# A change to a kernel

A Trainium2 kernel in raw Bass. Each change is traced through the code before it is run; then its result is given, and at the end why.

## The inputs

From the reference program:

~~~python
D_MODEL = 1024
BATCH = 1
SEQ = 1024
DEPTH = 1
HEAD_DIM = 64
NSA_HEADS = 8
NSA_KV_HEADS = 2
NSA_GROUP = NSA_HEADS // NSA_KV_HEADS
CMP_LEN = 32
CMP_STRIDE = 16
CMP_HIDDEN = 256
SEL_BLOCK = 64
SEL_TOPN = 16
NSA_WINDOW = 512
SEL_QBLK = 64
FORCE_SCORE = 1e4
DIL_PAIRS = ((128, 1), (512, 4), (2048, 16))
N_DIL_GROUPS = 3
DIL_HEADS_PER_GROUP = 4
DIL_HEADS = N_DIL_GROUPS * DIL_HEADS_PER_GROUP
QBLK = 128
NUM_BUCKETS = 32
REL_MAX_DIST = 2048
N_BIAS_HEADS = NSA_HEADS + DIL_HEADS
N_EXPERT_GROUPS = 4
EXPERTS_PER_GROUP = 8
N_EXPERTS = N_EXPERT_GROUPS * EXPERTS_PER_GROUP
TOPK_IN_GROUP = 2
D_EXPERT = 512
MOE_ROW_BLOCK = 256
RMS_EPS = 1e-6
NSA_Q_W = NSA_HEADS * HEAD_DIM
NSA_KV_W = 3 * 2 * NSA_KV_HEADS * HEAD_DIM
NSA_GATE_W = 3 * NSA_HEADS
DIL_QKV_W = 3 * DIL_HEADS * HEAD_DIM
MERGE_W = 2 * D_MODEL
IN_W = NSA_Q_W + NSA_KV_W + NSA_GATE_W + DIL_QKV_W + MERGE_W
NSA_OUT_W = NSA_HEADS * HEAD_DIM
DIL_OUT_W = DIL_HEADS_PER_GROUP * HEAD_DIM
def setup_inputs(seed: int = 0) -> dict:
    key = jax.random.key(seed)
    ks = jax.random.split(key, 24)
    def nrm(k, shape, s):
        return jax.random.normal(k, shape, jnp.float32) * s
    return {
        "x": nrm(ks[0], (BATCH, SEQ, D_MODEL), 1.0),
        "c": nrm(ks[1], (BATCH, D_MODEL), 1.0),
        "rel_bias": nrm(ks[2], (NUM_BUCKETS, N_BIAS_HEADS), 0.2),
        "ada_w": nrm(ks[3], (DEPTH, D_MODEL, 6 * D_MODEL), D_MODEL ** -0.5),
        "ada_b": nrm(ks[4], (DEPTH, 6 * D_MODEL), 0.01),
        "norm1": 1.0 + nrm(ks[5], (DEPTH, D_MODEL), 0.02),
        "norm2": 1.0 + nrm(ks[6], (DEPTH, D_MODEL), 0.02),
        "w_in": nrm(ks[7], (DEPTH, D_MODEL, IN_W), D_MODEL ** -0.5),
        "cmp_pos": nrm(ks[8], (DEPTH, 2, CMP_LEN, HEAD_DIM), 0.1),
        "cmp_w1": nrm(ks[9], (DEPTH, 2, CMP_LEN * HEAD_DIM, CMP_HIDDEN), (CMP_LEN * HEAD_DIM) ** -0.5),
        "cmp_w2": nrm(ks[10], (DEPTH, 2, CMP_HIDDEN, HEAD_DIM), CMP_HIDDEN ** -0.5),
        "w_up_nsa": nrm(ks[11], (DEPTH, NSA_OUT_W, D_MODEL), NSA_OUT_W ** -0.5),
        "w_up_dil": nrm(ks[12], (DEPTH, DIL_OUT_W, D_MODEL), DIL_OUT_W ** -0.5),
        "w_o": nrm(ks[13], (DEPTH, D_MODEL, D_MODEL), D_MODEL ** -0.5),
        "router_wg": nrm(ks[14], (DEPTH, D_MODEL, N_EXPERT_GROUPS), D_MODEL ** -0.5),
        "router_bg": nrm(ks[15], (DEPTH, N_EXPERT_GROUPS), 0.01),
        "router_we": nrm(ks[16], (DEPTH, D_MODEL, N_EXPERTS), D_MODEL ** -0.5),
        "router_be": nrm(ks[17], (DEPTH, N_EXPERTS), 0.01),
        "exp_w1": nrm(ks[18], (DEPTH, N_EXPERTS, D_MODEL, D_EXPERT), D_MODEL ** -0.5),
        "exp_w3": nrm(ks[19], (DEPTH, N_EXPERTS, D_MODEL, D_EXPERT), D_MODEL ** -0.5),
        "exp_w2": nrm(ks[20], (DEPTH, N_EXPERTS, D_EXPERT, D_MODEL), D_EXPERT ** -0.5),
        "norm_f": 1.0 + nrm(ks[21], (D_MODEL,), 0.02),
    }
def setup_inputs(seed=0):
    import zlib
    import numpy as np
    out = dict(_drawn_inputs(seed))
    spreads = {}
    factors = {'norm1': 2.962,
     'router_bg': 60.8,
     'router_be': 13.49,
     'norm_f': 7.519,
     'norm2': 2.945,
     'cmp_pos': 3.398}
    for name, (base, spread) in spreads.items():
        noise = np.random.default_rng([zlib.crc32(name.encode()), seed]).standard_normal(out[name].shape)
        drawn = base * np.exp(spread * noise) if base else spread * noise
        out[name] = __import__('jax').numpy.asarray(drawn.astype(out[name].dtype))
    for name, factor in factors.items():
        out[name] = (out[name] * factor).astype(out[name].dtype)
    return out
~~~

## The kernel

This version passes the check below. Parts that the changes do not touch are left out, as marked.

~~~python
from contextlib import ExitStack
import numpy as np
import concourse.bass as bass
from concourse import mybir
ALU = mybir.AluOpType
ACT = mybir.ActivationFunctionType
F32 = mybir.dt.float32
I32 = mybir.dt.int32
U32 = mybir.dt.uint32
AX = mybir.AxisListType.X
P = 128
BANK = 512
D = 1024
KD = D // P
S = 1024
NT = S // P
DH = 64
NSA_H, NSA_KV = 8, 2
DIL_G, DIL_H = 3, 4
# ... lines 20 to 23 left out
CMP_LEN, CMP_STRIDE, CMP_HID = 32, 16, 256
NC = (S - CMP_LEN) // CMP_STRIDE + 1
LP = CMP_LEN // 2
DIL = ((128, 1), (512, 4), (2048, 16))
NG, EPG, NE = 4, 8, 32
DE = 512
KE = DE // P
# ... lines 31 to 45 left out
R_Q, R_CK, R_CV, R_SK, R_WK, R_DQ = 0, 512, 640, 768, 896, 1024
# ... lines 47 to 57 left out
K_W = 705
# ... lines 59 to 62 left out
def shape_constants():
    small = np.zeros((P, K_W), np.float32)
# ... lines 65 to 105 left out
    def inc(self, instruction):
        instruction.then_inc(self.sem, 1)
        self.n += 1
        return self.n
    def wait(self, engine):
        engine.wait_ge(self.sem, self.n)
class Core:
# ... lines 113 to 118 left out
        self.psum = ctx.enter_context(nc.psum_tensor("psum", [P, 8, BANK], F32))
# ... lines 120 to 134 left out
        self.d_xn = dram("d_xn", (S, D))
        self.d_sum = dram("d_sum", (S, D))
        self.d_mod = dram("d_mod", (2, D))
    def sbuf(self, ctx, name, shape, dt=F32):
        return ctx.enter_context(self.nc.sbuf_tensor("sb_" + name, shape, dt))
# ... lines 140 to 147 left out
    def clear_semaphores(self, numbers):
        with self.nc.Block() as block:
            @block.gpsimd
            def _(pool):
                first = min(numbers)
                while first <= max(numbers):
# ... lines 154 to 156 left out
                    pool.sem_clear(range(first, last + 1))
                    first = min([n for n in numbers if n > last], default=last + 1)
def idle_products(pe, k, bank, n):
    for _ in range(n):
# ... lines 161 to 416 left out
def stage_projections(k, hT, vS, vD, gates, room, kc, vc, spare, ahead):
    nc = k.nc
    with ExitStack() as mem:
# ... lines 420 to 464 left out
        bank = lambda g, i: (7 * g + i) % 8
# ... lines 466 to 494 left out
        def _(pool):
# ... lines 496 to 501 left out
            for kv in range(2):
                pool.wait_ge(s_store[kv], 16 * (CMP_PAIR + 1))
                src = k.d_qk[R_CK + P * kv:R_CK + P * (kv + 1), :].rearrange("(h d) t -> d h t", d=DH)
                pool.dma_start(kT2[0:DH, kv], src).then_inc(s_kT, 16)
                pool.dma_start(kT2[DH:P, kv, :, 0:S - 1], src[:, :, 1:S]).then_inc(s_kT, 16)
            pool.wait_ge(s_kT, 64)
            for kv in range(2):
                for lp in range(LP):
                    src = kT2[:, kv, :, 2 * lp:2 * lp + CMP_STRIDE * (NC - 1) + 1:CMP_STRIDE]
                    dst = blk[:, kv, lp, :].rearrange("p (h c) -> p h c", h=NSA_KV)
                    col = 72 + LP * kv + lp
                    pool.tensor_scalar(dst, src, k.vecT[:, col:col + 1], None, ALU.add).then_inc(s_blk, 1)
# ... lines 514 to 519 left out
        def _(act):
            for g, (col, col2, row, scale) in enumerate(pairs):
# ... lines 522 to 524 left out
                act.activation(m1, k.psum[:, bank(g, M1), :], ACT.Copy, scale=scale).then_inc(s_m1, 1)
# ... lines 526 to 733 left out
        return next(s for s, mine in enumerate(self.chunks) if mine[-1][0] >= c)
    def of(self, s, engine):
        return [(c, part) for c, part in self.chunks[s] if self.engine[c] == engine]
def stage_nsa(k, vS, gates, kc, vc, o_nsa, q, ahead, turned):
    assert S // 64 <= 16
    nc = k.nc
    with ExitStack() as mem:
# ... lines 741 to 752 left out
        small = sb("small", [P, 2, 3, 6])
# ... lines 754 to 758 left out
        CMP, SEL, WIN = 0, 1, 2
        order = lambda i: range(NT) if i % 2 == 0 else reversed(range(NT))
# ... lines 761 to 763 left out
        width = lambda t, kind: NC if kind == CMP else P * ntiles(t, kind)
# ... lines 765 to 768 left out
        before = [sum(2 * len(kinds) for _, _, kinds in steps[:s]) for s in range(NS + 1)]
# ... lines 770 to 773 left out
        def bias(s, n, x):
            i, t, kinds = steps[s]
# ... lines 776 to 792 left out
        def _(pe):
            pe.wait_ge(s_keys, 64)
            for s in range(NS + 2):
                if s < NS:
                    i, t, kinds = steps[s]
# ... lines 798 to 816 left out
                if 0 <= v < NS:
                    kinds = steps[v][2]
# ... lines 819 to 828 left out
                if 0 <= v < NS:
                    i, t, kinds = steps[v]
                    if v % 2 == 0 and v >= 2:
                        pe.wait_ge(s_fin, v // 2)
                    for c, part in turns.chunks[v]:
                        pe.wait_ge(s_copied[turns.engine[c]], turns.count[c])
                        for pos, (x, n, j) in enumerate(part):
                            kind = kinds[n]
# ... lines 837 to 846 left out
        def _(act):
# ... lines 848 to 853 left out
            for s in range(NS + 1):
                mine = turns.of(s - 1, 0) if s >= 1 else []
                if s < NS:
                    i, t, kinds = steps[s]
# ... lines 858 to 869 left out
        def _(dve):
            dve.wait_ge(s_clear, 4)
            for s in range(NS + 3):
# ... lines 873 to 891 left out
                if s < NS:
                    i, t, kinds = steps[s]
                    if s % (2 * NT) == 0:
                        dve.wait_ge(s_b[i % 2], 96 * (i // 2 + 1))
                    for x in range(2):
                        for n, kind in enumerate(kinds):
                            no, w, off = soft_no(s, n, x), width(t, kind), offset(t, kind)
                            dve.wait_ge(s_scores, score_no(s, len(kinds) - 1, x))
# ... lines 900 to 902 left out
                            src = k.psum[:, 2 * x:2 * x + 2, :].rearrange("p a b -> p (a b)")[:, off:off + w]
# ... lines 904 to 926 left out
def stage_dilated(k, vD, spare, turned, hold):
    nc = k.nc
    with ExitStack() as mem:
# ... lines 930 to 949 left out
        def ntiles(s, m):
            n, slot = steps[s]
# ... lines 952 to 955 left out
        def score_keys(s, m, half):
            n, slot = steps[s]
            slot = slot + m
# ... lines 959 to 1001 left out
        def _(pe):
            for s in range(NS + 2):
                if s < NS:
                    n, slot = steps[s]
# ... lines 1006 to 1028 left out
                if 0 <= v < NS:
                    n, slot = steps[v]
# ... lines 1031 to 1046 left out
        def _(act):
# ... lines 1048 to 1053 left out
            for s in range(NS + 1):
                mine = turns.of(s - 1, 0) if s >= 1 else []
                if s < NS:
                    n, slot = steps[s]
# ... lines 1058 to 1068 left out
        def _(dve):
            for s in range(NS + 3):
                v = s - 3
                if 0 <= v:
                    n, slot = steps[v]
# ... lines 1074 to 1077 left out
                if s < NS:
                    n, slot = steps[s]
                    if slot == 0:
                        dve.wait_ge(s_in[n] if n else k.s_set0, 48)
                    for x in range(2):
                        for m in range(2):
# ... lines 1084 to 1088 left out
                            dve.tensor_tensor_reduce(probs[s % 3][x][:, 2 * P * m:2 * P * m + w],
                                                     k.psum[:, 2 * (s % 2) + x, 2 * P * m:2 * P * m + w],
                                                     score_bias(s, m, x), -1.0, FLOOR, ALU.add, ALU.min,
                                                     stage[n][:, slot + m, x, DH + 1:DH + 2]).then_inc(s_biased, 1)
# ... lines 1093 to 1098 left out
class Hold:
    def __init__(self, k, ctx):
        self.all = k.front[:, 6 * S:6 * S + 2 * 2 * KD * P + 2 * 6 * P]
        W, N = 2 * KD * P, 4 * P
        self.wm = [self.all[:, W * s:W * (s + 1)].rearrange("p (g k c) -> p g k c", g=2, k=KD) for s in range(2)]
        self.wn = [self.all[:, 2 * W + N * s:2 * W + N * (s + 1)].rearrange("p (k c) -> p k c", k=4) for s in range(2)]
        first = 2 * W + 2 * N
# ... lines 1106 to 1119 left out
def stage_merge(k, hT, oT, o_nsa, room, mT, g1row, g2row, w_o, hold, s_wo):
    nc = k.nc
    with ExitStack() as mem:
        k.stage = mem
        sb = lambda n, s, d=F32: k.sbuf(mem, "g_" + n, s, d)
        HB, HK = BANK // 2, KD // 2
# ... lines 1126 to 1156 left out
        bank = lambda c, i: (7 * c + i) % 4
# ... lines 1158 to 1188 left out
        def _(dve):
# ... lines 1190 to 1205 left out
            def add(c, i, dst, src):
                dve.wait_ge(s_done, done(c, i))
                dve.tensor_tensor(dst, k.psum[:, bank(c, i), :], src, ALU.add).then_inc(s_used, 1)
# ... lines 1209 to 1229 left out
            def join_group(g):
                wide = w[:, g].unsqueeze(3).to_broadcast([P, NT, DIL_H, DH])
# ... lines 1232 to 1332 left out
        def _(act):
# ... lines 1334 to 1339 left out
            for c in range(KD):
# ... lines 1341 to 1343 left out
                act.copy(m1, k.psum[:, bank(c, M1), :]).then_inc(s_m1, 1)
# ... lines 1345 to 1352 left out
        def _(pe):
            def turn(ns):
                for n in ns:
# ... lines 1356 to 1360 left out
                    for q in range(4):
                        t = 4 * tg + q
                        src = o_nsa[:, t, c * P:(c + 1) * P] if c < 4 else \
                            o_dil[:, t].rearrange("p h d -> p (h d)")[:, (c - 4) * P:(c - 3) * P]
                        mm = pe.transpose(k.psum[:, 4 + n % 4, q * P:(q + 1) * P], src, k.ident)
                    mm.then_inc(s_tr, 1)
            def product(c, i, wt, x):
# ... lines 1368 to 1371 left out
                for kk in range(HK):
                    mm = pe.matmul(k.psum[:, bank(c, i), :], wt[:, kk, :], x[:, kk, :], start=(kk == 0), stop=(kk == HK - 1))
                mm.then_inc(s_done, 1)
            def ups(c, half):
                t = slice(half * BANK, (half + 1) * BANK)
# ... lines 1377 to 1401 left out
            for c in range(KD + 1):
# ... lines 1403 to 1420 left out
                    product(c, M7, sums[:, 2], tok[2])
                if c >= 1:
                    ups(c - 1, 1)
                if c < KD:
                    pe.wait_ge(s_tok, 4)
# ... lines 1426 to 1432 stand in the diff
RING = 10
SPARE = RING - 2
# ... lines 1435 to 1446 stand in the diff
    with ExitStack() as mem:
        k.stage = mem
        sb = lambda n, s, d=F32: k.sbuf(mem, "h_" + n, s, d)
        xn = [room[:, i * D:(i + 1) * D] for i in range(2)]
        x2T = [room[:, (2 + i) * D:(3 + i) * D].rearrange("p (k t) -> p k t", k=KD) for i in range(2)]
        tmp = [room[:, 4 * D + i * BANK:4 * D + (i + 1) * BANK] for i in range(2)]
        HK, NPAIR = KD // 2, NT // 2
# ... lines 1454 to 1456 left out
        wide = lambda at: k.front[:, at:at + HK * BANK].rearrange("p (k n) -> p k n", k=HK)
        t1, t2 = wide(2 * 4 * D), wide(2 * 4 * D + HK * BANK)
# ... lines 1459 to 1467 left out
        bank = lambda u, i: (7 * u + i) % 4
# ... lines 1469 to 1473 left out
        small = room[:, 6 * D:]
# ... lines 1475 to 1477 left out
        def scratch(*shape):
            n = 1
            for d in shape:
                n *= d
            flat = small[:, at[0]:at[0] + n]
            at[0] += n
            assert at[0] <= small.shape[1]
            names = " ".join(f"a{i}" for i in range(len(shape)))
            sizes = {f"a{i}": d for i, d in enumerate(shape)}
            return flat.rearrange(f"p ({names}) -> p {names}", **sizes) if len(shape) > 1 else flat
        wrs = scratch(KD, NG + NE)
        rbs = scratch(NG + NE)
        logits = scratch(NT, NG + NE)
        gmax, se, pg, gm_, dv, ev, es, er = (scratch(NT) for _ in range(8))
        dl, el, eq, cand, one, gmask = (scratch(NT, NG) for _ in range(6))
        lem = scratch(NT, NE)
        top = scratch(NT, 8)
        ef = scratch(NT, 2)
        both = scratch(NT + 1, NE)
        key, diag, above, hotr = (scratch(NE) for _ in range(4))
        ssa, ssb, part, var, std, rstd = (scratch(NT) for _ in range(6))
# ... lines 1499 to 1516 left out
        def _(sp):
# ... lines 1518 to 1520 left out
            for i, w in enumerate((k.exp_w1, k.exp_w3)):
                sp.dma_start(*expert_matrix(w, slice(0, 1), k.front[:, 4 * D * i:4 * D * (i + 1)], False)
# ... lines 1523 to 1530 left out
            for p, t in enumerate(TILE):
                sp.wait_ge(s_x, max(added(p, 0), added(p, 1)))
                sp.dma_start(k.d_sum[t * P:(t + 1) * P, :], x2[:, t, :]).then_inc(s_sum if t else s_sum0, 16)
                sp.wait_ge(s_xn, p + 1)
                sp.dma_start(k.d_xn[t * P:(t + 1) * P, :], xn[p % 2]).then_inc(s_store[p % 2], 16)
            sp.wait_ge(s_done, done(NPAIR - 1, M3))
            sp.dma_start(*expert_matrix(k.exp_w2, slice(0, 1), k.front[:, 4 * D * 2:4 * D * 3], True)).then_inc(k.s_first[2], 16)
# ... lines 1538 to 1647 left out
        def _(dve):
            const = lambda c, n: k.const[:, c:c + n]
            v = Count(s_v)
            tt, red, ts, stt = dve.tensor_tensor, dve.tensor_reduce, dve.tensor_scalar, dve.scalar_tensor_tensor
# ... lines 1652 to 1665 left out
            def add(u, i, dst, src):
                dve.wait_ge(s_done, done(u, i))
                tt(dst, k.psum[:, bank(u, i), :], src, ALU.add).then_inc(s_used, 1)
# ... lines 1669 to 1688 left out
            def root(t):
                col = slice(t, t + 1)
                dve.wait_ge(s_ss, 2 * t + 1)
                ts(part[:, col], ssa[:, col], 1.0 / D, EPS, ALU.mult, ALU.add).then_inc(s_part, 1)
                dve.wait_ge(s_ss, 2 * t + 2)
                dve.wait_ge(s_part, t + 1)
                stt(var[:, col], ssb[:, col], 1.0 / D, part[:, col], ALU.mult, ALU.add).then_inc(s_var, 1)
# ... lines 1696 to 1702 left out
            def choose(lo, hi):
# ... lines 1704 to 1708 left out
                v.inc(ts(eq[:, r], dl[:, r], 0.0, -4.0, ALU.is_equal, ALU.mult)); v.wait(dve)
# ... lines 1710 to 1714 left out
                v.inc(ts(gmask[:, r], one[:, r], -MASKED, MASKED, ALU.mult, ALU.add)); v.wait(dve)
# ... lines 1716 to 1794 left out
            v.inc(ts(es, ev, 1.0, None, ALU.add)); v.wait(dve)
# ... lines 1796 to 1802 left out
            rank, keyc = chosen.rank[e], chosen.keyc[e]
# ... lines 1804 to 1807 left out
            v.inc(ts(above[e], key[e], keyc, None, ALU.is_gt)); v.wait(dve)
            v.inc(red(rank, above[e], AX, ALU.add)); v.wait(dve)
            ts(hotr[e], k.const[e, K_E32:K_E32 + NE], rank, None, ALU.is_equal).then_inc(s_hotr, 1)
# ... lines 1811 to 1818 left out
        def _(act):
# ... lines 1820 to 1846 left out
            for u in range(NPAIR + 1):
# ... lines 1848 to 1855 left out
                if u < NPAIR:
# ... lines 1857 to 1859 left out
                    act.copy(m1, k.psum[:, bank(u, M1), :]).then_inc(s_m1, 1)
# ... lines 1861 to 1876 left out
class Chosen:
    def __init__(self, k, ctx, rows):
# ... lines 1879 to 1892 left out
        self.off, self.cap, self.delta, self.oend = (cols[:, i:i + 1] for i in range(4))
        self.rank, self.keyc, self.row0 = part(1), part(1), part(NT)
        self.rowhot0 = rows[:, 1, :].rearrange("p (t r) -> p t r", t=NT)
        self.be_i = k.sbuf(ctx, "be_i", [1, NE], I32)
def stage_moe(k, rows, chosen, g2row):
    nc = k.nc
    with ExitStack() as mem:
# ... lines 1900 to 1904 left out
        xg = [sb(f"xg{i}", [P, D]) for i in range(2)]
        xT = [sb(f"xT{i}", [P, KD, P]) for i in range(2)]
        sg = [sb(f"sg{i}", [P, 2, P]) for i in range(2)]
        hT = sb("hT", [P, KE, P])
        ys = [sb(f"ys{i}", [P, D]) for i in range(2)]
        g2half = sb("g2half", [P, BANK])
        warm = sb("warm", [P, 1])
        idx_big = sb("idx_big", [P, NBIG + NOVER], I32)
        idx_small = sb("idx_small", [P, NE - NBIG], I32)
        idx_first = sb("idx_first", [P, 1], I32)
        idx_over = sb("idx_over", [P, 1], I32)
        w_big, w_small, w_over = sb("w_big", [P, NBIG + NOVER]), sb("w_small", [P, NE - NBIG]), sb("w_over", [P, 1])
# ... lines 1917 to 1919 left out
        gate_w = lambda slot: ring[slot].rearrange("p (k n) -> p k n", k=KD)
        down_w = lambda slot: ring[slot].rearrange("p (c n) -> p c n", c=KE)
        spare = rows[:, 2:, :].rearrange("p a b -> p (a b)")
        at = [0]
        def scratch(*shape):
            n = 1
            for d in shape:
                n *= d
            flat = spare[:, at[0]:at[0] + n]
            at[0] += n
            assert at[0] <= (NT - 2) * D
            names = " ".join(f"a{i}" for i in range(len(shape)))
            sizes = {f"a{i}": d for i, d in enumerate(shape)}
            return flat.rearrange(f"p ({names}) -> p {names}", **sizes) if len(shape) > 1 else flat
        hot, wts, be_i = chosen.hot, chosen.wts, chosen.be_i
        diag = scratch(4, NE)
        perexp = ys[1][:, 0:4 * NE].rearrange("p (q e) -> p q e", q=4)
        moving = ys[1][:, 4 * NE:(4 + 3 * NT) * NE].rearrange("p (a b) -> p a b", a=3)
        late, moved, base = (moving[:, i, :].rearrange("p (t e) -> p t e", t=NT) for i in range(3))
        pick = scratch(2, NT, NE)
        dest, quot, unit, row = (scratch(2, NT) for _ in range(4))
        rowhot = ys[0][:, :].rearrange("p (j r) -> p j r", j=2 * NT)
        here, inunit = scratch(2 * NT, UNITS), scratch(2 * NT, 2, UNITS)
# ... lines 1943 to 1949 stand in the diff
        (s_v, s_table0, s_idx0, s_nover, s_start, s_diag, s_perexp, s_rowhot, s_onehots, s_slots, s_idx, s_be, s_nf) = (k.sem("m_" + n) for n in (
            "dve", "first_table", "first_slots", "overs", "over_starts", "expert_diag", "expert_rows", "row_onehots", "slot_onehots", "slots_ps", "slots", "blocks", "norm_f"))
        s_w = [k.sem(f"m_w{i}") for i in range(RING)]
        s_g = [k.sem(f"m_gathered{i}") for i in range(2)]
        s_st, s_zeroed = k.sem("m_summed"), k.sem("m_zeroed")
        (s_turned, s_xT, s_gu, s_silu, s_hid, s_y, s_ys, s_g2) = (k.sem("m_" + n) for n in (
            "turned", "xT", "gate_up", "silu", "hidden", "y", "ys", "g2half"))
        (s_ow, s_og, s_ocopy, s_ot, s_oxT, s_ogu, s_osilu, s_ohid, s_oy, s_oys, s_ost, s_odone) = (k.sem("m_over_" + n) for n in (
            "w", "gathered", "copied", "turned", "xT", "gate_up", "silu", "hidden", "y", "ys", "summed", "done"))
        s_all = k.sem("m_all_summed")
        s_ya = [k.sem(f"m_rows{t}") for t in range(NT)]
        s_fs = k.sem("m_final")
        s_ss, s_var, s_std, s_rstd, s_fin = (k.sem("m_" + n) for n in (
            "ss", "var", "std", "rstd", "fin"))
        s_passed = k.sem("m_pool_passed")
# ... lines 1965 to 1971 stand in the diff
        ROWS0 = UNITS * CAPS
        gathers = lambda b: 16 * (b // 2 + 1)
        nf = ring[4][:, 0:D]
        def extra(eng):
            eng.wait_ge(s_be, 1)
            return eng.value_load(no_i[0:1, 0:1], min_val=0, max_val=NOVER)
        @block.sync
        def _(sp):
            for b in range(1, NE):
                e = sp.value_load(be_i[0:1, order[b]:order[b] + 1], min_val=0, max_val=NE - 1)
                for i, w in enumerate((k.exp_w1, k.exp_w3, k.exp_w2)):
# ... lines 1983 to 1992 left out
                    sp.dma_start(*expert_matrix(w, bass.ds(e, 1), ring[slot_of(b, i)], i == 2)).then_inc(s_w[slot_of(b, i)], 16)
            sp.wait_ge(s_y, NE)
            n = extra(sp)
            with sp.If(n > 0):
                with sp.Fori(0, NOVER) as i:
                    with sp.If(i < n):
                        e = sp.value_load(bo_i[0:1, bass.ds(i, 1)], min_val=0, max_val=NE - 1)
                        sp.wait_ge(s_oy, i + 1)
                        for j, w in enumerate((k.exp_w1, k.exp_w3, k.exp_w2)):
                            sp.dma_start(*expert_matrix(w, bass.ds(e, 1), ring[j], j == 2)).then_inc(s_ow, 16)
            sp.dma_start(nf, k.norm_f.partition_broadcast(P)).then_inc(s_nf, 16)
            sp.wait_ge(s_all, 1)
            for t in range(0, NT, 2):
                sp.dma_start(ya[t], k.d_sum[t * P:(t + 1) * P, :]).then_inc(s_ya[t], 16)
# ... lines 2007 to 2011 left out
        def _(pool):
            halves = k.d_xn.rearrange("s (h d) -> (s h) d", h=2)
            sums = k.d_sum.rearrange("s (h d) -> (s h) d", h=2)
            pool.memset(xg[0][:, :], 0.0).then_inc(s_zeroed, 1)
# ... lines 2016 to 2018 left out
            pool.indirect_dma_start(xg[0][:, :], None, k.d_xn, bass.IndirectOffsetOnAxis(ap=idx_first[:, 0:1], axis=0),
                                    bounds_check=S - 1, oob_is_err=False).then_inc(s_g[0], 16)
            pool.memset(xg[1][:, :], 0.0).then_inc(s_zeroed, 1)
            pool.wait_ge(s_zeroed, 2)
            pool.wait_ge(s_idx, 1)
            def add(b):
                r = order[b]
                pool.wait_ge(s_ys, b + 1)
                if b >= 1:
# ... lines 2028 to 2035 stand in the diff
                                            ys[b % 2][:, 0:BANK], None, bounds_check=2 * (S - 1 + 1) - 1, oob_is_err=False,
                                            compute_op=ALU.add).then_inc(s_st, 16)
            for b in range(1, NE):
                if b >= 2:
                    pool.wait_ge(s_turned, b - 1)
# ... lines 2041 to 2048 stand in the diff
                                            bass.IndirectOffsetOnAxis(ap=idx_small[:, r - NBIG:r - NBIG + 1], axis=0),
                                            bounds_check=2 * S - 1, oob_is_err=False).then_inc(s_g[b % 2], 16)
                if b == 1:
                    pool.wait_ge(s_idx, 2)
                if b >= 3:
# ... lines 2054 to 2060 left out
            with pool.If(n > 0):
                with pool.Fori(0, NOVER) as i:
                    with pool.If(i < n):
                        pool.wait_ge(s_ot, i + 1)
                        pool.wait_ge(s_oys, i + 1)
                        pool.tensor_copy(idx_over[:, :], idx_big[:, bass.ds(i + NBIG, 1)]).then_inc(s_ocopy, 1)
                        pool.tensor_copy(w_over[:, :], w_big[:, bass.ds(i + NBIG, 1)]).then_inc(s_ocopy, 1)
                        pool.wait_ge(s_ocopy, 2 * i + 2)
                        settle(pool, s_passed)
                        pool.indirect_dma_start(xg[0][:, :], None, k.d_xn,
                                                bass.IndirectOffsetOnAxis(ap=idx_over[:, 0:1], axis=0),
                                                bounds_check=S - 1, oob_is_err=False).then_inc(s_og, 16)
                        pool.wait_ge(s_oys, i + 2)
                        settle(pool, s_passed)
                        pool.indirect_dma_start(k.d_sum, bass.IndirectOffsetOnAxis(ap=idx_over[:, 0:1], axis=0),
                                                ys[0][:, :], None, bounds_check=S - 1, oob_is_err=False, compute_op=ALU.add
                                                ).then_inc(s_ost, 16)
                        pool.wait_ge(s_ost, 16 * i + 16)
                        pool.sem_inc(s_odone, 1)
            pool.sem_inc(s_all, 1)
        @block.scalar
# ... lines 2082 to 2088 stand in the diff
                last.then_inc(done, 1)
            act.wait_ge(s_turned, 1)
            modulate(xT[0], width[0], s_xT, range(4))
            modulate(xT[0], width[0], s_xT, range(4, KD))
            for b in range(NE):
                for half in range(2):
# ... lines 2095 to 2097 left out
                    gate = k.psum[:, half, 0:4 * width[b]].rearrange("p (c g n) -> p c g n", c=2, g=2)[:, :, 0, :]
                    act.activation(sg[half][:, :, 0:width[b]], gate, ACT.Silu).then_inc(s_silu, 1)
                    if half == (0 if b else 1) and b + 1 < NE:
                        act.wait_ge(s_turned, b + 2)
                        modulate(xT[(b + 1) % 2], width[b + 1], s_xT)
            n = extra(act)
            with act.If(n > 0):
                with act.Fori(0, NOVER) as i:
                    with act.If(i < n):
                        act.wait_ge(s_ot, i + 2)
                        modulate(xT[0], CAPB, s_oxT)
# ... lines 2109 to 2114 left out
            for t in range(1, NT, 2):
                act.dma_start(ya[t], k.d_sum[t * P:(t + 1) * P, :]).then_inc(s_ya[t], 16)
# ... lines 2117 to 2119 left out
            for t in range(NT):
# ... lines 2121 to 2123 left out
                act.activation(ys[t % 2][:, :], ya[t], ACT.Square, accum_out=ss[:, t:t + 1]).then_inc(s_ss, 1)
# ... lines 2125 to 2130 left out
        def _(dve):
            const = lambda c, n: k.const[:, c:c + n]
            v = Count(s_v)
            tt, red, ts, stt = dve.tensor_tensor, dve.tensor_reduce, dve.tensor_scalar, dve.scalar_tensor_tensor
            e = slice(0, NE)
            off, cap, delta, oend = (a[e] for a in (chosen.off, chosen.cap, chosen.delta, chosen.oend))
            prior = k.psum[:, 7, 0:NT * NE].rearrange("p (t e) -> p t e", t=NT)
# ... lines 2138 to 2147 stand in the diff
            dve.wait_ge(s_table0, 1)
            v.inc(ts(pad0, k.psum[:, 3, 0:1], 0.0, const(K_PAD, 1), ALU.is_equal, ALU.mult)); v.wait(dve)
            v.inc(stt(real0, k.psum[:, 3, 0:1], -1.0, pad0, ALU.add, ALU.add)); v.wait(dve)
            dve.tensor_copy(idx_first[:, :], real0).then_inc(s_idx0, 1)
            dve.wait_ge(s_start, 1)
            v.inc(stt(delta, k.psum[e, 1, 0:1], float(P), off, ALU.mult, ALU.subtract))
            v.inc(tt(oend, k.psum[e, 1, 0:1], nover[e], ALU.add)); v.wait(dve)
            v.inc(ts(delta, delta, cap, float(ROWS0), ALU.subtract, ALU.add)); v.wait(dve)
# ... lines 2156 to 2167 left out
            v.inc(ts(quot, dest, 1.0 / CAPS, 0.5 / CAPS - 0.5, ALU.mult, ALU.add)); v.wait(dve)
            v.inc(ts(unit, quot, ROUND, None, ALU.add)); v.wait(dve)
            v.inc(ts(unit, unit, ROUND, None, ALU.subtract)); v.wait(dve)
            v.inc(stt(row, unit, -float(CAPS), dest, ALU.mult, ALU.add))
            def units(at, inside, first, n):
                v.inc(tt(at, unit.rearrange("p j t -> p (j t)").unsqueeze(2).to_broadcast([P, 2 * NT, n]),
                         const(K_I128 + first, n).unsqueeze(1).to_broadcast([P, 2 * NT, n]), ALU.is_equal)); v.wait(dve)
                for j in range(2):
                    mine = slice(NT * j, NT * (j + 1))
# ... lines 2177 to 2182 left out
            halves = (slice(0, CAPS), slice(CAPS, P))
            pairs = lambda src, half: src[halves[half]].rearrange("p (b two) -> p b two", two=2)[:, :, half]
            def tokens(bank, first, n):
                v.inc(ts(pad[:, first:first + n], k.psum[:, bank, 0:n], 0.0, const(K_PAD, 1), ALU.is_equal, ALU.mult))
                v.wait(dve)
                v.inc(stt(real[:, first:first + n], k.psum[:, bank, 0:n], -1.0, pad[:, first:first + n], ALU.add, ALU.add))
# ... lines 2189 to 2191 left out
            tt(rowhot, row.rearrange("p j t -> p (j t)").unsqueeze(2).to_broadcast([P, 2 * NT, CAPS]),
               const(K_I128, CAPS).unsqueeze(1).to_broadcast([P, 2 * NT, CAPS]), ALU.is_equal).then_inc(s_rowhot, 1)
# ... lines 2194 to 2197 left out
            for half in range(2):
                v.inc(dve.tensor_copy(idx_big[halves[half], 0:NBIG], pairs(real[:, 0:2 * NBIG], half)))
            v.wait(dve)
            ts(idx_small[:, :], real[:, 2 * NBIG:UNITS], 2.0, const(K_HALF, 1), ALU.mult, ALU.add).then_inc(s_idx, 1)
            for half in range(2):
                v.inc(dve.tensor_copy(w_big[halves[half], 0:NBIG], pairs(k.psum[:, 4, UNITS:UNITS + 2 * NBIG], half)))
            v.wait(dve)
            dve.tensor_copy(w_small[:, :], k.psum[:, 4, UNITS + 2 * NBIG:2 * UNITS]).then_inc(s_idx, 1)
            def hidden(b):
                for half in range(2):
# ... lines 2208 to 2210 left out
                    up = k.psum[:, half, 0:4 * width[b]].rearrange("p (c g n) -> p c g n", c=2, g=2)[:, :, 1, :]
                    tt(hT[:, 2 * half:2 * half + 2, 0:width[b]], up, sg[half][:, :, 0:width[b]], ALU.mult
# ... lines 2213 to 2216 left out
            for half in range(2):
                v.inc(dve.tensor_copy(idx_big[halves[half], NBIG:], pairs(real[:, UNITS:], half)))
                v.inc(dve.tensor_copy(w_big[halves[half], NBIG:], pairs(k.psum[:, 7, 2 * NOVER:4 * NOVER], half)))
# ... lines 2220 to 2224 left out
            v.inc(ts(bo_i[:, :], bo[0:1], float(NE - 1), None, ALU.min)); v.wait(dve)
            dve.tensor_copy(no_i[:, :], perexp[0:1, 3, NE - 1:NE]).then_inc(s_be, 1)
            dve.wait_ge(s_be, 1)
            for half in range(2):
                part = slice(CAPS * half, CAPS * (half + 1))
                dve.tensor_copy(g2half[part, :], g2row[part, BANK * half:BANK * (half + 1)]).then_inc(s_g2, 1)
            dve.wait_ge(s_g2, 2)
            for b in range(NE):
                if b >= 1:
                    hidden(b)
                dve.wait_ge(s_y, b + 1)
                if b >= 2:
# ... lines 2237 to 2244 stand in the diff
            dve.sem_inc(s_oys, 1)
            dve.wait_ge(s_st, 16 * NE)
            n = extra(dve)
            with dve.If(n > 0):
                with dve.Fori(0, NOVER) as i:
                    with dve.If(i < n):
# ... lines 2251 to 2257 left out
                        stt(ys[0][:, :], k.psum[:, 4:6, :].rearrange("p a b -> p (a b)"), w_over[:, 0:1], g2row[:, :],
                            ALU.mult, ALU.mult).then_inc(s_oys, 1)
            dve.wait_ge(s_nf, 16)
            def variance(t):
                dve.wait_ge(s_ss, t + 1)
                ts(var[:, t:t + 1], ss[:, t:t + 1], 1.0 / D, EPS, ALU.mult, ALU.add).then_inc(s_var, 1)
            variance(0)
            for t in range(NT):
                if 1 <= t and t + 1 < NT:
                    variance(t + 1)
                col = slice(t, t + 1)
# ... lines 2269 to 2271 left out
                stt(ya[t], ya[t], rstd[:, col], nf, ALU.mult, ALU.mult).then_inc(s_fin, 1)
# ... lines 2273 to 2275 left out
        def _(pe):
# ... lines 2277 to 2281 left out
            pe.matmul(k.psum[0:NE, 1, 0:1], k.const[0:NE, K_TRI:K_TRI + NE], nover[0:NE], start=True, stop=True
# ... lines 2283 to 2287 left out
            def tables(some, inside, n):
                pe.wait_ge(s_onehots, some + 1)
                for j in range(2 * NT):
                    for half in range(2):
                        mm = pe.matmul(k.psum[CAPS * half:CAPS * (half + 1), (4, 7)[some], 0:2 * n], rowhot[:, j, :],
                                       inside[:, j, :, :].rearrange("p a b -> p (a b)"),
# ... lines 2294 to 2300 stand in the diff
                tr.then_inc(done, 1)
            def gate_up(c, w, x, views, rest=None):
                for which in range(2):
                    col = (2 * (c % 2) + which) * w
                    for kk in range(KD):
                        if kk == KD // 2 and which == 0 and rest:
# ... lines 2307 to 2319 stand in the diff
            pe.wait_ge(s_idx0, 1)
            pe.wait_ge(s_g[0], 16)
            turn(xg[0], width[0], s_turned)
            pe.wait_ge(s_rowhot, 1)
            tables(0, inunit, UNITS)
            for b in range(NE):
                views = [gate_w(slot_of(b, 0)), gate_w(slot_of(b, 1))]
# ... lines 2327 to 2333 left out
                for c in range(KE):
                    if c % 2 == 0 and b >= 1:
                        pe.wait_ge(s_hid, 2 * (b - 1) + c // 2 + 1)
                    mm = gate_up(c, width[b], xT[b % 2], views, 2 if b == 0 and c == 0 else None)
                    if c == 1:
                        mm.then_inc(s_gu, 1)
                        if 1 <= b and b + 1 < NE:
                            pe.wait_ge(s_g[(b + 1) % 2], gathers(b + 1))
                            turn(xg[(b + 1) % 2], width[b + 1], s_turned)
                mm.then_inc(s_gu, 1)
                if b == 0:
                    tables(1, inunit_o, 2 * NOVER)
                    pe.wait_ge(s_g[1], gathers(1))
                    turn(xg[1], width[1], s_turned)
                if b >= 2:
                    pe.wait_ge(s_ys, b - 1)
# ... lines 2350 to 2356 left out
                for c in range(KE):
                    if c % 2 == 0:
                        pe.wait_ge(s_hid, 2 * b + c // 2 + 1)
                    mm = down(c, width[b], 4 + 2 * (b % 2), down_w(slot_of(b, 2)))
# ... lines 2361 to 2363 left out
            pe.wait_ge(s_ys, NE)
            n = extra(pe)
            with pe.If(n > 0):
                with pe.Fori(0, NOVER) as i:
                    with pe.If(i < n):
                        pe.wait_ge(s_og, 16 * i + 16)
                        turn(xg[0], CAPB, s_ot)
                        pe.wait_ge(s_oxT, i + 1)
                        pe.wait_ge(s_ow, 48 * i + 48)
                        for c in range(KE):
                            mm = gate_up(c, CAPB, xT[0], [gate_w(0), gate_w(1)])
# ... lines 2375 to 2377 left out
                        for c in range(KE):
                            mm = down(c, CAPB, 4, down_w(2))
                        mm.then_inc(s_oy, 1)
def build(nc, args):
    with ExitStack() as ctx:
# ... lines 2383 to 2388 left out
        rows = k.sbuf(ctx, "rows", [P, KD, S])
# ... lines 2390 to 2393 left out
        g2row = k.sbuf(ctx, "g2row", [P, D])
        with ExitStack() as mix:
            oT = k.front[:, 0:6 * S].rearrange("p (a b) -> p a b", a=6)
# ... lines 2397 to 2413 left out
            mT = k.sbuf(mix, "mT", [P, KD, S])
            g1row = k.sbuf(mix, "g1row", [P, D])
            w_o = k.sbuf(mix, "w_o_sb", [P, KD, D])
            stage_merge(k, rows, oT, o_nsa, room, mT, g1row, g2row, w_o, hold, s_wo)
# ... lines 2418 to 2436 left out
~~~

## The check

Each version is built for the chip and then run in the instruction-level simulator with its race detector on. The run must end, and the outputs must be finite and agree with the reference within bounds. A version can fail by a data race, a semaphore race, a deadlock, NaN or inf, wrong values, a read of memory that it has not written, or a refusal by the build. The simulator fills memory that was never written with NaN and refuses most reads of bytes that still belong to an earlier tile.

## Change 1, to the kernel above

~~~diff
--- before.py
+++ after.py
@@ -1426,7 +1426,8 @@
                     product(c, M4, wm[:, 1, HK:], tok[3])
                     pe.wait_ge(s_sums, 4 * c + 4)
                     product(c, M3, sums[:, 3], quarter(1, 1))
-NBIG, CAPB, CAPS = 13, P, P // 2
+NWIDE, NBIG, CAPB, CAPS = 7, 13, P, P // 2
+CAPW, CAPM = 112, 80
 NOVER = 19
 UNITS = 2 * NBIG + (NE - NBIG)
 NUNITS = UNITS + 2 * NOVER
@@ -1435,12 +1436,14 @@
 ROUND = 12582912.0
 PAD = 4 * S
 def block_order():
-    big, small = iter(range(NBIG)), iter(range(NBIG, NE))
-    kinds = (1, 1, 0, 1, 0, 1, 0, 0) + 3 * (1, 0, 0, 1, 0, 1, 0, 0)
-    return [next(big) if kind else next(small) for kind in kinds]
+    kinds = (1, 2, 0, 1, 0, 2, 0, 0) + 2 * (1, 0, 0, 2, 0, 1, 0, 0) + (2, 0, 0, 1, 0, 2, 0, 0)
+    ranks = (iter(range(NBIG, NE)), iter((0, *range(NWIDE, NBIG))), iter(range(1, NWIDE)))
+    return [next(ranks[kind]) for kind in kinds]
+def capacity(rank):
+    return CAPS if rank >= NBIG else CAPM if rank >= NWIDE or rank == 0 else CAPW
 def expert_matrix(w, e, slot, is_down):
     if is_down:
-        return slot.rearrange("p (c n) -> p c n", c=KE), w[0, e].rearrange("e (k p) n -> p (e k) n", p=P)
+        return slot.rearrange("p (k n) -> p k n", k=KE // 2), w[0, e].rearrange("e (k p q) n -> p (e k) (q n)", p=P, q=2)
     return slot.rearrange("p (h c) -> p h c", h=2), w[0, e].rearrange("e (h p q) n -> p (e h) (q n)", h=2, p=P)
 def stage_out(k, mT, g1row, w_o, x2, chosen, s_wo, room):
     nc = k.nc
@@ -1943,7 +1946,7 @@
         here_o, inunit_o = scratch(2 * NT, 2 * NOVER), sb("inunit_o", [P, 2 * NT, 2, 2 * NOVER])[:, :, :, :]
         pad, real = sb("pad", [P, NUNITS])[:, :], sb("real", [P, NUNITS])[:, :]
         pad0, real0 = scratch(1), scratch(1)
-        cntc, excess, where, big, nover = (scratch(1) for _ in range(5))
+        cntc, excess, where, big, wide, first, nover = (scratch(1) for _ in range(7))
         over = scratch(NT)
         oended = moving[:, :, :].rearrange("p a b -> p (a b)")[:, 0:NOVER * NE].rearrange("p (o e) -> p o e", e=NE)
         bo = sb("bo", [P, NOVER])[:, :]
@@ -1965,7 +1968,7 @@
         block = k.block(mem)
         order = block_order()
         isbig = [r < NBIG for r in order]
-        width = [CAPB if b else CAPS for b in isbig]
+        width = [capacity(r) for r in order]
         slot_of = lambda b, i: (3 * b + i) % RING
         loads = lambda b, i: 16 * ((3 * b + i) // RING + (0 if (3 * b + i) % RING < AHEAD else 1))
         ya = [ring[t // 4][:, (t % 4) * D:(t % 4 + 1) * D] for t in range(NT)]
@@ -2028,8 +2031,9 @@
                     pool.wait_ge(s_st, 16 * b)
                 settle(pool, s_passed)
                 if isbig[b]:
-                    pool.indirect_dma_start(k.d_sum, bass.IndirectOffsetOnAxis(ap=idx_big[:, r:r + 1], axis=0),
-                                            ys[b % 2][:, :], None, bounds_check=S - 1, oob_is_err=False, compute_op=ALU.add
+                    some = slice(0, width[b])
+                    pool.indirect_dma_start(k.d_sum, bass.IndirectOffsetOnAxis(ap=idx_big[some, r:r + 1], axis=0),
+                                            ys[b % 2][some, :], None, bounds_check=S - 1, oob_is_err=False, compute_op=ALU.add
                                             ).then_inc(s_st, 16)
                 else:
                     pool.indirect_dma_start(sums, bass.IndirectOffsetOnAxis(ap=idx_small[:, r - NBIG:r - NBIG + 1], axis=0),
@@ -2041,8 +2045,9 @@
                 settle(pool, s_passed)
                 r = order[b]
                 if isbig[b]:
-                    pool.indirect_dma_start(xg[b % 2][:, :], None, k.d_xn,
-                                            bass.IndirectOffsetOnAxis(ap=idx_big[:, r:r + 1], axis=0),
+                    some = slice(0, width[b])
+                    pool.indirect_dma_start(xg[b % 2][some, :], None, k.d_xn,
+                                            bass.IndirectOffsetOnAxis(ap=idx_big[some, r:r + 1], axis=0),
                                             bounds_check=S - 1, oob_is_err=False).then_inc(s_g[b % 2], 16)
                 else:
                     pool.indirect_dma_start(xg[b % 2][:, 0:BANK], None, halves,
@@ -2082,7 +2087,7 @@
         def _(act):
             def modulate(dst, w, done, some=range(KD)):
                 for kk in some:
-                    src = (k.psum[:, 2 + kk // 4, (kk % 4) * P:(kk % 4 + 1) * P] if w == CAPB else
+                    src = (k.psum[:, 2 + kk // 4, (kk % 4) * P:(kk % 4) * P + w] if w > CAPS else
                            k.psum[:, 2, (kk % 4) * P + CAPS * (kk // 4):(kk % 4) * P + CAPS * (kk // 4 + 1)])
                     last = act.activation(dst[:, kk, 0:w], src, ACT.Identity, scale=k.rowmod[:, 0, kk:kk + 1],
                                           bias=k.rowmod[:, 1, kk:kk + 1])
@@ -2138,10 +2143,13 @@
             spread = lambda q: perexp[:, q, :].unsqueeze(1).to_broadcast([P, NT, NE])
             rank, keyc = chosen.rank[e], chosen.keyc[e]
             v.inc(ts(cntc[e], keyc, k.const[e, K_KEYC:K_KEYC + 1], 1.0 / NE, ALU.add, ALU.mult))
-            v.inc(ts(big[e], rank, float(NBIG), float(CAPS), ALU.is_lt, ALU.mult))
+            v.inc(ts(big[e], rank, float(NBIG), float(CAPM - CAPS), ALU.is_lt, ALU.mult))
+            v.inc(ts(wide[e], rank, float(NWIDE), float(CAPW - CAPM), ALU.is_lt, ALU.mult))
+            v.inc(ts(first[e], rank, 1.0, float(CAPM - CAPW), ALU.is_lt, ALU.mult))
             v.inc(ts(where[e], rank, float(NBIG), None, ALU.min)); v.wait(dve)
-            v.inc(ts(cap, big[e], float(CAPS), None, ALU.add))
+            v.inc(stt(wide[e], wide[e], float(CAPS), first[e], ALU.add, ALU.add))
             v.inc(ts(off, rank, where[e], float(CAPS), ALU.add, ALU.mult)); v.wait(dve)
+            v.inc(tt(cap, big[e], wide[e], ALU.add)); v.wait(dve)
             v.inc(tt(excess[e], cntc[e], cap, ALU.subtract)); v.wait(dve)
             v.inc(ts(over[e], k.const[e, K_M128:K_M128 + NT], excess[e], None, ALU.is_lt)); v.wait(dve)
             red(nover[e], over[e], AX, ALU.add).then_inc(s_nover, 1)
@@ -2237,8 +2245,9 @@
                     dve.wait_ge(s_st, 16 * (b - 1))
                 y = 4 + 2 * (b % 2)
                 if isbig[b]:
-                    stt(ys[b % 2][:, :], k.psum[:, y:y + 2, :].rearrange("p a b -> p (a b)"), w_big[:, order[b]:order[b] + 1],
-                        g2row[:, :], ALU.mult, ALU.mult).then_inc(s_ys, 1)
+                    some = slice(0, width[b])
+                    stt(ys[b % 2][some, :], k.psum[some, y:y + 2, :].rearrange("p a b -> p (a b)"),
+                        w_big[some, order[b]:order[b] + 1], g2row[some, :], ALU.mult, ALU.mult).then_inc(s_ys, 1)
                 else:
                     stt(ys[b % 2][:, 0:BANK], k.psum[:, y, :], w_small[:, order[b] - NBIG:order[b] - NBIG + 1],
                         g2half[:, :], ALU.mult, ALU.mult).then_inc(s_ys, 1)
@@ -2294,7 +2303,7 @@
                                        start=(j == 0), stop=(j == 2 * NT - 1))
                 mm.then_inc(s_slots, 1)
             def turn(src, w, done):
-                for kk in range(KD if w == CAPB else KD // 2):
+                for kk in range(KD if w > CAPS else KD // 2):
                     first = kk // 4 * BANK + kk % 4
                     tr = pe.transpose(k.psum[:, 2 + kk // 4, (kk % 4) * P:(kk % 4 + 1) * P],
                                       src[:, first:first + 4 * (P - 1) + 1:4], k.ident)
@@ -2307,13 +2316,14 @@
                             pe.wait_ge(s_xT, rest)
                         for h in range(2):
                             part = slice(CAPS * h, CAPS * (h + 1))
+                            first = c // 2 * 2 * P + c % 2 + 2 * CAPS * h
                             mm = pe.matmul(k.psum[part, c // 2, col:col + w],
-                                           views[which][:, kk, c * P + CAPS * h:c * P + CAPS * (h + 1)], x[:, kk, 0:w],
+                                           views[which][:, kk, first:first + 2 * CAPS - 1:2], x[:, kk, 0:w],
                                            start=(kk == 0), stop=(kk == KD - 1))
                 return mm
             def down(c, w, bank, view):
                 for h in range(2):
-                    out = k.psum[:, bank + h, :] if w == CAPB else k.psum[w * h:w * (h + 1), bank, :]
+                    out = k.psum[0:w, bank + h, :] if w > CAPS else k.psum[w * h:w * (h + 1), bank, :]
                     mm = pe.matmul(out, hT[:, c, 0:w], view[:, c, h * BANK:(h + 1) * BANK],
                                    start=(c == 0), stop=(c == KE - 1))
                 return mm
~~~

### Trace

1. The hunks, in order.
- Constants: `NWIDE = 7`, `CAPW = 112`, `CAPM = 80`. `UNITS`, `NOVER`, `CAPB` and `CAPS` stay.
- `block_order` gets three kinds, and `capacity(rank)` is new. The down-weight DMA view becomes `[P, 2, 2048]` with rows `(k p q)`.
- Scratch: two more single columns, `wide` and `first`.
- `width` comes from `capacity`.
- The Pool scatter-add of big blocks uses partitions `0:width[b]` of `idx_big` and `ys`.
- The Pool gather into `xg` uses the same slice.
- ACT `modulate` reads `w` columns of banks 2 and 3 when `w > CAPS`.
- DVE: `cap` is built from `big`, `wide` and `first`, with one more `v.wait`.
- The DVE write of `ys` is sliced to `some` on all four operands.
- PE `turn` tests `w > CAPS`.
- PE `gate_up` takes stride-2 weight columns, and `down` writes `psum[0:w]`.

2. Block order. The tuples hold these counts of kinds 0, 1 and 2: (1,2,0,1,0,2,0,0) has 4, 2, 2. (1,0,0,2,0,1,0,0) twice has 10, 4, 2. (2,0,0,1,0,2,0,0) has 5, 1, 2. The totals are 19, 7, 6. The iterators hold 19 ranks (13..31), 7 ranks (0, 7..12) and 6 ranks (1..6), so none runs dry. The big/small pattern equals the old one position by position, so every count that depends on `isbig` stays. `order` starts 0, 1, 13, 7, 14, 2 and `width` starts 80, 112, 64, 80, 64, 112.

3. Does the device `cap` equal `capacity`? `big` = 16 for rank < 13, `wide` = 32 for rank < 7, and `first` = −32 for rank < 1. The `stt` gives `wide + 64 + first`, then `cap = big + wide`.
- Rank 0: 16 + 32 + 64 − 32 = 80.
- Rank 3: 16 + 32 + 64 = 112.
- Rank 9: 16 + 64 = 80.
- Rank 20: 64.

All four match. For ordering, the `v.wait` after `where` covers `big`, `wide` and `first`. The `v.wait` after `off` covers the in-place `stt`, and `tt(cap, ...)` has its own wait before `excess`. All operands are sliced by `e` and start at partition 0. `wide` and `first` are written on `[e]` before they are read on `[e]`. The name `first` is shadowed inside `units`, `tokens`, `turn` and `gate_up` by parameters or local assignments, and `pool` does not use it, so the scratch binding is untouched. The scratch total against `(NT - 2) * D` = 6144: the printed items give 128 + 512 + 64 + 720 + 1440 + 608 + 2 + 7 + 8 = 3489, far below the limit.

4. Slot addresses. `off = (rank + min(rank, 13)) * 64` is unchanged, so big ranks keep 128 slots. `delta = start*128 − off − cap + ROWS0` moves tokens beyond `cap` to overflow rows. The lines that choose late tokens are left out. Slots from `cap` to 127 of a big rank then hold the pad index, which the unsliced first gather (`idx_first`) skips by `bounds_check`, or they fetch real rows that `modulate` ignores past column 80.

5. Can the overflow count pass `NOVER` = 19? With 2048 picks, an expert needs ceil(excess/128) blocks. Rank 0 holds at most 1024 tokens, hence at most 8 blocks. A small rank overflows only if 13 experts hold more than 64 each. For m overflowing experts, blocks ≤ m + (2048 − Σcap)/128. With m = 2 this is about 2 + 14 = 16. With m = 8, Σcap = 832, about 8 + 9 = 17. With m = 13, Σcap = 1232, about 13 + 6 = 19. More than 19 needs many ranks just over their caps while ranks 1..6 may sit under 112: a near-uniform load of 64 gives at most about 16 experts over 64, and 13 of those have caps of 80 or more. The group bias scaled by 60.8 gives a spread of about 0.6 in the logits, a moderate skew. Some expert probably exceeds its cap, so the overflow loop probably runs, with a few blocks.

6. Down weights. Partition p, chunk k now holds rows k·256 + 2p + q, laid out as `(q n)`. `down_w` views the slot as `p (c n)`, c = 4, n = 1024, so c = 2k + q and row = (c//2)·256 + 2p + c%2. The slot size is 2·2048 = 4096, as before. Rows k·256 + 2p and k·256 + 2p + 1 are adjacent in DRAM, so `(q n)` is contiguous.

7. Gate/up columns. Output partition is 64h + j, with column `first + 2j`, where `first` = (c//2)·256 + c%2 + 128h. That equals (c//2)·256 + c%2 + 2(64h + j), the same hidden index as in step 6.
- c = 0, h = 0: slice 0:127:2, 64 columns.
- c = 1, h = 1: 129:256:2, 64 columns.
- c = 3, h = 1: 385:512:2, last column 511, inside 512.

A step of 2 lies within the column-step range that the Trainium skill, "TensorE: Matmul & The Clock Gate", gives for the weight path, and the operand is a free-dimension stride in SBUF.

8. PSUM columns. `col = (2*(c%2) + which) * w`. For w = 112 the groups start at 0, 112, 224, 336 and end at 448 ≤ 512. For w = 80 they end at 320. The readers use `0:4*width[b]` rearranged with c = 2, g = 2, matching `col`. Groups in a bank quadrant run one after another over `kk`, so a later `start` clears only bits of finished groups.

9. `down` with w = 112. `hT[:, c, 0:112]` is written by `hidden` over `0:width[b]`, and the output is `psum[0:112, bank+h]`. With w = 80, partitions 80..95 get bits set and no data, according to the Trainium skill, "PSUM — Partial Sum Buffer". Could a later group add onto stale data there? Each group opens with `start=(c == 0)`, which clears its quadrants. The DVE reads only `psum[some]`, exactly the written partitions.

10. Overflow loop. It passes `CAPB` = 128 > 64, so `turn`, `modulate` and `down` take the full branch: `psum[0:128]`, columns `0:128`. It reads `xg[0]`, zeroed by `pool.memset`, and writes all of `xT[0]` and `ys[0]` before their use. It shares `expert_matrix`, `gate_up` and `down`, so the new layout holds there too.

11. Partial gathers. `turn` transposes all 128 partitions of `xg`. Partitions past `width[b]` hold the memset zeros or earlier rows, all written and finite. They land in columns past `w`, which nobody reads. `xT[:, kk, 0:w]` is written and read at the same w. The scatter reads `ys[some]`, just written under `s_ys`. The Trainium skill, "DMA: Bandwidth & Descriptors", states that on the software path all 16 engines post their increment whatever the shape, so `s_g` and `s_st` still rise by 16 for 80 or 112 partitions.

12. Weighing. No wait was removed, counts other than those of `s_v` keep their values, and the layouts of steps 6 and 7 agree. The riskiest new access is the indirect DMA on 80 or 112 partitions, closed by the shared `some = slice(0, width[b])` on index, data and DVE write. Second comes the overflow loop running with more blocks, which depends on left-out lines and on the data. The version is expected to pass.

Verdict before the run: it passes the check (chance of passing: 82 in 100).

### Result

The version passed the check. It also gave the right result on a Trainium2 chip.

## Why change 1 passed

A near version read memory that it had not written, or went out of bounds:

~~~text
RuntimeError: Attempt to read data for sbuf tensor sb_m_ys1 (id: 100) accessed memory that's potentially conflicting with
  - sb_h_s2 (line 139, 
~~~

From that version to this one:

~~~diff
--- before.py
+++ after.py
@@ -2032,6 +2032,7 @@
                 settle(pool, s_passed)
                 if isbig[b]:
-                    pool.indirect_dma_start(k.d_sum, bass.IndirectOffsetOnAxis(ap=idx_big[:, r:r + 1], axis=0),
-                                            ys[b % 2][:, :], None, bounds_check=S - 1, oob_is_err=False, compute_op=ALU.add
+                    some = slice(0, width[b])
+                    pool.indirect_dma_start(k.d_sum, bass.IndirectOffsetOnAxis(ap=idx_big[some, r:r + 1], axis=0),
+                                            ys[b % 2][some, :], None, bounds_check=S - 1, oob_is_err=False, compute_op=ALU.add
                                             ).then_inc(s_st, 16)
                 else:
@@ -2045,6 +2046,7 @@
                 r = order[b]
                 if isbig[b]:
-                    pool.indirect_dma_start(xg[b % 2][:, :], None, k.d_xn,
-                                            bass.IndirectOffsetOnAxis(ap=idx_big[:, r:r + 1], axis=0),
+                    some = slice(0, width[b])
+                    pool.indirect_dma_start(xg[b % 2][some, :], None, k.d_xn,
+                                            bass.IndirectOffsetOnAxis(ap=idx_big[some, r:r + 1], axis=0),
                                             bounds_check=S - 1, oob_is_err=False).then_inc(s_g[b % 2], 16)
                 else:
~~~

The exposed place is the scatter-add out of `ys`. The DVE now writes only `ys[b % 2][some, :]`, and here the reader shrinks with it. The line that does so is `ys[b % 2][some, :], None, bounds_check=S - 1`, with `idx_big[some, r:r + 1]`.

The near version still read `ys[b % 2][:, :]`. Block 0 (width 80) uses `ys[0]`, which `rowhot` had already filled: 2·8·64 = 1024 columns on all partitions. Block 1 (rank 1, width 112) is the first scatter out of `ys[1]`. Its earlier users `perexp` and `moving` cover only the first (4 + 24)·32 = 896 columns. Partitions 112 to 127, columns 896 to 1023, were never written as `sb_m_ys1` and still belonged to an earlier tile, `sb_h_s2` in the message. The message names the tensors, not the instruction. Of the lines that differ, only the scatter reads `ys`.

The rule comes from the check and the message: most reads of bytes still owned by an earlier tile are refused. Before the change, the DVE wrote all 128 partitions, which covered the full read. On a chip those rows would likely carry pad indices and be skipped (not run).

The trace in hindsight. The forecast was right. Step 11 decided it: "The scatter reads `ys[some]`, just written under `s_ys`".

Step 5 is false in "at most about 16 experts over 64": 31·65 = 2015 ≤ 2048, so 31 can be. Step 7 misapplies "the column-step range": the skill page gives it for Fast Weight Load, which needs a 128-column weight, and these have 64.

Step 4 rested on left-out lines, and step 5 on a guess about the data. The simulator and chip runs settle the 80- and 112-partition indirect DMAs and the stride-2 weights. They settle the overflow count for these inputs only.

To carry over. When a producer is narrowed to `0:width` partitions, check every reader of that tile, indirect DMA sources with pad indices included. For any wider read, count which partitions and columns were already written under that tile's name.
